# A change to a kernel

A Trainium2 kernel in raw Bass. Each change is traced through the code before it is run; then its result is given, and at the end why.

## The inputs

From the reference program:

~~~python
D_MODEL = 2048
BATCH = 1
SEQ = 256
DEPTH = 1
N_MEM = 256
D_MIX = 2 * D_MODEL
D_SSD = D_MIX // 2
D_SC = D_MIX - D_SSD
SSD_HEADDIM = 64
SSD_HEADS = D_SSD // SSD_HEADDIM
SSD_GROUPS = 4
SSD_STATE = 128
SSD_CONV = 4
SSD_CHUNK = 256
D_XBC = D_SSD + 2 * SSD_GROUPS * SSD_STATE
DT_MIN = 1e-3
DT_MAX = 1e-1
SC_CONV = 3
SC_GROUPS = 16
XA_HEADS = 4
XA_HEADDIM = 128
D_XA = XA_HEADS * XA_HEADDIM
D_FF = ((8 * D_MODEL + 3 * 256 - 1) // (3 * 256)) * 256
NORM_EPS = 1e-5
D_IN_PROJ = D_SSD + D_XBC + SSD_HEADS + 3 * D_SC
IN_SPLITS = [D_SSD,
             D_SSD + D_XBC,
             D_SSD + D_XBC + SSD_HEADS,
             D_SSD + D_XBC + SSD_HEADS + D_SC,
             D_SSD + D_XBC + SSD_HEADS + 2 * D_SC]
D_MIX_2 = D_MODEL
D_POOL = D_MIX_2 // 4
D_HYENA = 3 * D_MIX_2 // 8
D_GMLP = D_MIX_2 - D_POOL - D_HYENA
POOL_WINDOWS = (2, 4, 8, 16)
N_POOL_GROUPS = len(POOL_WINDOWS)
POOL_GROUP_DIM = D_POOL // N_POOL_GROUPS
HYENA_GROUP_DIM = 128
CHUNK = 128
def setup_inputs(seed=0):
    out = dict(first_inputs(seed))
    for name, value in second_inputs(seed + 1).items():
        if name != "x":
            out[name + "_2"] = value
    return out
def setup_inputs(seed=0):
    import zlib
    import numpy as np
    out = dict(_drawn_inputs(seed))
    spreads = {}
    factors = {'ssd_conv_b': 3.171,
     'd_skip': 6.956,
     'ssd_norm': 4.543,
     'sc_norm': 4.616,
     'mem_norm': 8.0,
     'norm_xa': 8.0,
     'norm_ffn': 4.46,
     'pool_b_2': 6.734,
     'hy_short_b_2': 8.0,
     'hy_filt_freq1_2': 8.0,
     'hy_filt_freq2_2': 23.059,
     'gm_ln_g_2': 3.082,
     'gm_ln_b_2': 8.0,
     'ffn_conv_b_2': 5.179,
     'norm_ffn_2': 3.046}
    for name, (base, spread) in spreads.items():
        noise = np.random.default_rng([zlib.crc32(name.encode()), seed]).standard_normal(out[name].shape)
        drawn = base * np.exp(spread * noise) if base else spread * noise
        out[name] = __import__('jax').numpy.asarray(drawn.astype(out[name].dtype))
    for name, factor in factors.items():
        out[name] = (out[name] * factor).astype(out[name].dtype)
    return out
~~~

## The kernel

This version passes the check below. Parts that the changes do not touch are left out, as marked.

~~~python
import concourse.bass as bass
from concourse import mybir
F32 = mybir.dt.float32
F32R = mybir.dt.float32r
ALU = mybir.AluOpType
ACT = mybir.ActivationFunctionType
AX = mybir.AxisListType
D = 2048
FT = 44
UN = 1024
NRAW = 4
NW = 4
AHEAD = 3
SC = 128.0 ** -0.5
PARAMS = [
    ("norm_mix", 16), ("conv_w", 96), ("conv_b", 24), ("ssd_norm", 16), ("d_skip", 16),
    ("sc_w", 48), ("sc_norm", 16), ("mem_norm", 16), ("norm_xa", 16), ("norm_ffn", 16),
    ("norm_final", 16), ("norm_mix_2", 16), ("pool_b", 4), ("pool_scale", 4), ("hy_w", 54),
    ("hy_b", 18), ("hy_skip", 6), ("norm_ffn_2", 16), ("fc_w", 264), ("fc_b", 88),
    ("dt_bias", 1), ("a_log", 1), ("f_b1", 1), ("f_fr1", 1), ("f_b2", 1),
    ("f_fr2", 1), ("rcnt", 64),
]
POFF = {}
# ... lines 24 to 27 left out
NPAR = _o
MAP = {}
# ... lines 30 to 35 left out
NWORDS = _o
class Col:
    def __init__(self, n, kind, i, src, c, groups, X, w, kn, ph, pair):
        self.n, self.kind, self.i, self.src, self.c = n, kind, i, src, c
        self.groups, self.X, self.w, self.kn, self.ph = groups, X, w, kn, ph
        self.pair = n % 2 if pair is None else pair
        self.before = None
class Waits:
    def __init__(self, e):
        self.e, self.passed = e, {}
    def wait_ge(self, sem, n):
        if self.passed.get(id(sem), 0) < n:
            self.e.wait_ge(sem, n)
            self.passed[id(sem)] = n
EVAC = ("k", "u", "c", "b", "bc", "xs", "z", "q", "gate", "up", "hv", "hx1", "hx0", "pool", "gu")
CONV = {"c": 3, "bc": 4, "xs": 4, "hv": 3, "hx1": 3, "hx0": 3, "gate2": 3, "up2": 3}
def columns():
    cols, units = [], []
    def add(kind, i, src, c, groups, X, ph, w=256, kn=4, pair=None, run=True):
        col = Col(len(cols), kind, i, src, c, list(groups), X, w, kn, ph, pair)
        col.before = ([None] + [d for d in cols if d.pair == col.pair])[-1]
        cols.append(col)
        if run:
            units.extend((col, g) for g in col.groups)
        return col
# ... lines 61 to 120 left out
    def turned(kind, chunk, wd, ph):
        for c in range(4):
            add(kind, c, wd, c, [k // 2 for k in chunk[::2]], "F1", ph, w=512, kn=2, pair=c if c > 1 else None)
# ... lines 124 to 139 left out
COLS, UNITS = columns()
NU = len(UNITS)
def of(kind):
    return [c for c in COLS if c.kind == kind]
def convs(col):
    return CONV.get(col.kind + "2" if col.kind in ("gate", "up") and col.ph == 4 else col.kind, 0)
# ... lines 146 to 173 left out
EVN, CVN, RTN, RDN, PREV = tables()
U_OSC = [[c for c in COLS if c.src == "w_osc"][7].last, [c for c in COLS if c.src == "w_osc"][-1].last]
U_OSSD = [c for c in COLS if c.src == "w_ossd"][-1].last
U_X1 = [max(c.last for c in COLS if c.X == "1" and c.ph == ph) for ph in range(5)]
U_O = [c for c in COLS if c.src == "w_o"][-1].last
U_O0 = [c for c in COLS if c.src == "w_o"][0].first
U_DOWN = [[c for c in COLS if c.src == w] for w in ("w_down", "w_down_2")]
U_OUT2 = [c for c in COLS if c.src == "w_out_2"][-1].last
SSD0 = {}
def slot_reader(f, kt):
    if kt < 16:
        return U_O if f == 0 else U_OUT2
    return [c for c in U_DOWN[f] if c.groups[0] * c.kn <= kt - 16 < (c.groups[-1] + 1) * c.kn][-1].last
def schedule():
    at = {}
    def put(s, piece, i):
        at.setdefault(s, []).append((piece, i))
# ... lines 191 to 209 left out
    def root(step, ni, d=(0, 1, 1, 2)):
        put(step, "nfin", ni)
        put(step + d[0], "nroot", ni)
        put(step + d[1], "nfinb", ni)
        put(step + d[2], "nbc", ni)
        put(step + d[3], "ntr", ni)
        put(step + d[3] + 1, "nrs", ni)
    root(10, 0)
    for st in range(2):
# ... lines 219 to 227 left out
    for c in COLS:
# ... lines 229 to 358 left out
        if c.kind == "gate" and c.i == 0:
            s = U_O + 1
            put(s, "fload", 0)
            put(s + 6, "fw3", 0)
            put(s + 5, "fz1m", 0)
            put(s + 9, "fz1", 0)
            put(s + 12, "fz2m", 0)
            put(s + 13, "fz2", 0)
            put(s + 14, "fzs", 0)
            for n in range(6):
                put(s + 16 + 3 * (n // 3), "fhm", n)
                put(s + 17 + 3 * (n // 3) + n % 3 // 2, "fh", n)
            for st in range(2):
                put(s + 22 + st, "fsum", st)
            for n in range(8):
                put(s + 26 + 3 * (n // 4), "fkm", n)
                put(s + 27 + 3 * (n // 4) + n % 4 // 2, "fk", n)
        if c.kind in ("hv", "hx1", "hx0"):
            put(es + 1, "conv", c)
        if c.kind == "hv" and c.i == 0:
            put(c.first, "bload", 0)
        if c.kind == "hx1":
            put(e + 3, "zmul", c)
        if c.kind == "hx1" and c.i == 2:
            for n in range(4):
                put(e + 2 + 2 * (n // 2), "ztm", n)
                put(e + 3 + 2 * (n // 2), "zt", n)
            for n, d in enumerate((4, 4, 6, 6, 6, 6, 8, 8)):
                put(e + d, "zfm", n)
                put(e + d + (2 if n == 5 else 1), "zf", n)
            for n, d in enumerate((9, 11, 14, 16)):
                put(e + d, "zk", n)
            for hf, d in ((0, 13), (1, 18)):
                put(e + d, "zc", hf)
                for i in range(3):
                    put(e + d + 2, "zim", 3 * hf + i)
                    put(e + d + 3 + i // 2, "zi", 3 * hf + i)
        if c.kind == "gv":
            put(e + 1, "vgelu", c)
        if c.kind == "gv" and c.i == 1:
            b = e + 8
            for st in range(2):
                put(b + 2 * st, "ln0", st)
# ... lines 402 to 422 left out
ONE = [(k, 0, m) for k in range(8) for m in range(2)]
EVEN = [(k, i, m) for k in range(4) for i in range(2) for m in range(2)]
HEAD = ([(k, i, m) for m in range(2) for k in range(2) for i in range(2)] + [(2, i, m) for m in range(2) for i in range(2)] +
        EVEN[12:])
TWOS = [(k, i, m) for k in range(4) for m in range(2) for i in range(2)]
OTHER = {"nmm", "nmm2", "ntr", "ntr2", "snt", "bmm", "dt5", "cbm", "ssd0", "ssd3", "sn0", "fz1m", "fz2m", "fhm", "fkm", "ztm", "zfm", "zim",
# ... lines 429 to 442 left out
PLAN = schedule()
STEPS = sorted(PLAN)
ORDER = unit_orders()
XCH = ((0, 2), (2, 4), (4, 8), (8, 12), (12, 16))
def halves(u):
    return 4 * u + 4 if u < 2 else u + 7
def program(nc, T_):
    guards = []
    def sem(name):
        g = nc.semaphore(name)
        guards.append(g)
        return g.__enter__()
    BASE = (nc.sbuf_base + 31) // 32 * 32
    slab = nc.sbuf_tensor("slab", [128, NWORDS + 8], F32)
    slab.__enter__()
    def at(name, words, dt=F32, base=None):
        return nc.alloc_sbuf_tensor_at(name, [128, words], dt, offset=4 * MAP[base or name] + BASE)
    hT = at("hT", 4096)
    X1 = at("X1", 8192, F32R)
    XG = at("XG", 8192, F32R)
# ... lines 463 to 472 left out
    RS = at("RS", 512)
    A = at("A", 13824)
    XM = at("XM", 13824, F32R, base="A")
    pguards = [nc.psum_tensor(f"ps{i}", [128, 512], F32) for i in range(8)]
    banks = [g.__enter__() for g in pguards]
# ... lines 478 to 480 left out
    d_par0, d_par, d_ident, d_mask, d_f1, d_f2, d_b2 = (sem("d_" + n) for n in ("par0", "par", "ident", "mask", "f1", "f2", "b2"))
# ... lines 482 to 487 left out
        "bsh", "bsl", "yh", "yl", "oh", "ol", "ph", "pl", "poh", "pol", "hoh", "hol", "guh", "gul"))
    sq, acc, fold, nmm, nsq, nv = (sem(n) for n in ("sq", "acc", "fold", "nmm", "nsq", "nv"))
    sq2, acc2, fold2, nmm2, fA, fv, hA, hP = (sem(n) for n in ("sq2", "acc2", "fold2", "nmm2", "fA", "fv", "hA", "hP"))
    s_ones, s_pad, s_gg, vc = (sem(n) for n in ("ones", "pad", "gg", "vc"))
    d_tok, tsq, nbc, ntr, nrs = [sem(f"d_tok{i}") for i in range(2)], sem("tsq"), sem("nbc"), sem("ntr"), sem("nrs")
    snb, snt, snc = (sem(n) for n in ("snb", "snt", "snc"))
    cG, bG, bsq, bsqV, gn, brA, br = (sem(n) for n in ("cG", "bG", "bsq", "bsqV", "gn", "brA", "br"))
    dtA, dtV, dtP, xbc, cb, cbv, zs = (sem(n) for n in ("dtA", "dtV", "dtP", "xbc", "cb", "cbv", "zs"))
    d_acs, d_bb = sem("d_acs"), [sem(f"d_bb{i}") for i in range(3)]
    sT, sx, sR, sE, sMg, sMv, sY, s4, s5, sS, s6 = (sem(n) for n in (
        "sT", "sx", "sR", "sE", "sMg", "sMv", "sY", "s4", "s5", "sS", "s6"))
    snm, snA, snv, yv = (sem(n) for n in ("snm", "snA", "snv", "yv"))
    qk, sm, dv, ex, pt, ptc, pv = (sem(n) for n in ("qk", "sm", "dv", "ex", "pt", "ptc", "pv"))
    gs, pr = sem("gs"), sem("pr")
    fP, fV, fl, fsA, fsV = sem("fP"), sem("fV"), sem("fl"), sem("fsA"), sem("fsV")
    zm, zP, zA, zfP, zfA, zfV, zkV, zkG, ziP, ziV, hoV = (sem(n) for n in (
        "zm", "zP", "zA", "zfP", "zfA", "zfV", "zkV", "zkG", "ziP", "ziV", "hoV"))
    vg_s, lnV, lnA, lnG, gP, gV, ug, um = (sem(n) for n in ("vg", "lnV", "lnA", "lnG", "gP", "gV", "ug", "um"))
    pV, pP, p2V = (sem(n) for n in ("pV", "pP", "p2V"))
    htP, htA, og, outA, outV = (sem(n) for n in ("htP", "htA", "og", "outA", "outV"))
    def P(name, i=0, p=128):
        return par[0:p, POFF[name] + i:POFF[name] + i + 1]
    def a_(off, n, p=128):
        return A[0:p, off:off + n]
    def tile(i, n=1):
        return Tt[:, 256 * i:256 * (i + n)]
    def EVb(c, i=0, n=1):
        return tile(2 * (c.n % 2) + i, n)
    def Sb(c, i=0, n=1):
        return tile(4 + 2 * (c.n % 2) + i, n)
    def Rb(c, i):
        k = 2 * (c.n % 2) + i
        return Rt[:, 264 * k:264 * k + 264]
    def hp(q, st):
        return hT[:, 1024 * q + 512 * st:1024 * q + 512 * st + 512]
    def ocol(a, st, n=1):
        return vT[:, 160 + a + st:160 + a + st + n]
    gfin = lambda q: a_(4096 + 512 * q, 512)
    def bank(c, i):
        return banks[2 * c.pair + i]
    def dx(k):
        return d_x[[k < b for a, b in XCH].index(True)]
    def hk(k, n=1):
        return hT[:, k * 256:(k + n) * 256]
    def Xhi(X, k):
        return X[:, k * 512:k * 512 + 256]
    def Xlo(X, k):
        return X[:, k * 512 + 256:k * 512 + 512]
    def rsb(ni):
        i = (ni + 1) % 2
        return RS[:, 256 * i:256 * i + 256]
    memT = a_(8192, 4096)
    tok = lambda st: a_(4096 + 2048 * st, 2048)
    MORD = (0, 1, 2, 3, 12, 13, 14, 15, 4, 5, 6, 7, 8, 9, 10, 11)
# ... lines 542 to 547 left out
    XS = lambda j: a_(2048 + 256 * (j % 8), 256)
    ZS = lambda j: a_(4096 + 256 * (j % 8), 256)
    BT = lambda g: a_(6144 + 256 * g, 256)
    CT = lambda g: a_(7168 + 256 * g, 256)
# ... lines 552 to 559 left out
    bb = lambda q: a_(6400 + 512 * q, 512)
    acs_dram = nc.dram_tensor("acs_rows", (16, 512), F32).ap()
    sacc = lambda g: tile(8 + g % 2)
    srs = lambda g: Rt[:, 264 * (4 + g % 2) + 3:264 * (4 + g % 2) + 259]
    vT = tile(12)
    qT = lambda hd: Gf[:, 3072 + 256 * hd:3328 + 256 * hd]
    Pp = lambda hd: Gf[:, 4096 + 512 * hd:4608 + 512 * hd]
    PT = lambda hd: Gf[:, 6144 + 512 * hd:6656 + 512 * hd]
    st_ = lambda hd, st, i: a_(13312 + 16 * hd + 8 * st + i, 1)
    KS = a_(0, 3072).rearrange("p (m c) -> p m c", m=4)
    Fm, IF = a_(3072, 512), a_(3584, 512)
    dec, w3, hf = a_(5888, 1536), a_(7424, 1536), a_(8960, 3072)
    feat, w1, w2 = a_(12032, 256, 33), a_(12288, 64, 33), a_(12352, 128, 64)
    fz, fk_, fz2 = a_(12480, 256, 64), a_(12736, 256), a_(12992, 256)
    w3h, w3l, fzs = XM[:, 4096:5632], XM[:, 7424:8960], XM[:, 13248:13504]
    zT = lambda e_: a_(5888 + 256 * e_, 256)
    x0 = lambda e_: a_(7424 + 256 * e_, 256)
    vg = lambda e_: a_(8960 + 256 * e_, 256)
    ws, bs, wp = a_(10496, 768), a_(11264, 768), a_(12032, 512)
    ce, cones = a_(12544, 280), a_(12832, 256)
    gain2, zt, vt = Gf[:, 0:1536], Gf[:, 2048:3584], Gf[:, 6656:8192]
    zf = [v.rearrange("p (m c) -> p m c", m=4) for v in (Gf[:, 5120:6656], a_(4096, 1536))]
    zd = lambda h2, q: zt[:, 768 * q + 384 * h2:768 * q + 384 * h2 + 384]
    zta, ztb, ztc = (Gf[:, 3584 + 384 * i:3584 + 384 * i + 384] for i in range(3))
    def norm_of(c):
        return 1 if c.kind == "k" else c.ph + 1 if c.ph else 0
    def ev_done(c):
        if c.kind == "r":
            return rP, RTN[c.n]
        if c.kind == "rn":
            return (acc2, c.i) if c.i < 7 else (nmm2, 1)
        return evD, EVN[c.n]
    def s_done(c):
        n = 2 * c.i + 2
        if c.kind == "rn":
            return (acc, 7 * c.ph + c.i) if c.i < 7 else (nmm, c.ph + 1)
        return {"c": (cG, n), "b": (bG, n), "bc": (xbc, n), "xs": (xbc, n + 8), "gate": (pr, n), "up": (pl, n),
                "hx1": (zm, n), "pool": (pV, 7 * n), "gu": (gul, n)}[c.kind]
# ... lines 598 to 611 left out
    def ev_out(c, i):
        if c.kind == "k":
            return kT(2 * c.i + i)
        if c.kind == "u":
            return Uo[i]
        if c.kind == "z":
            return ZS(2 * c.i + i)
        if c.kind == "q":
            return qT(2 * c.i + i)
        if c.kind != "c" and convs(c):
            return Rb(c, i)[:, 3:259]
        return Sb(c, i)
    def conv_out(c, i):
        if c.kind == "c":
            return Co[i]
        if c.kind == "hv":
            return zT(2 * c.i + i)
        if c.kind == "hx0":
            return x0(2 * c.i + i)
        return Sb(c, i)
    def conv_of(c, i):
        n = 2 * c.i + i
        return {"c": (1, "sc_w", 16, n, None), "bc": (0, "conv_w", 24, 16 + n, "conv_b"), "xs": (0, "conv_w", 24, n, "conv_b"),
                "hv": (2, "hy_w", 18, 12 + n, "hy_b"), "hx1": (2, "hy_w", 18, 6 + n, "hy_b"), "hx0": (2, "hy_w", 18, n, "hy_b"),
                "gate": (2, "fc_w", 88, n - 44, "fc_b"), "up": (2, "fc_w", 88, n, "fc_b")}[c.kind]
    def col_of(ni, a, n=2):
        return vT[:, 64 + 8 * ni + a:64 + 8 * ni + a + n]
    def col2(a):
        return vT[:, 112 + a:114 + a]
    def cols_sn(g, a):
        return vT[:, 120 + 8 * g + a:122 + 8 * g + a]
    def sbank(g):
        return banks[7 if g == 3 else 6]
    def sn_at(g, n):
        if g < 2:
            return 5 * g + n
        return 9 + g if n == 1 else 11 + 4 * (g - 2) + n
    def nbank(ni):
        return banks[4 if ni in (2, 4, 5) else 6]
    def spread(ni):
        return tile(8 if ni == 0 else 10 if ni == 1 else 9)
    def norm_gain(ph, k):
        if ph == 3:
            return gg[:, k:k + 1]
        return P({1: "norm_xa", 2: "norm_ffn", 4: "norm_ffn_2"}[ph], k)
    def sq_of(ni, p, c):
        if p == 0:
            return tile(8, 2)
        return Sb(c, 0, 2) if c else tile(4 + 2 * (p % 2), 2)
    def no(ni):
        return ni - (ni > 1)
    RN = {c.ph + 1: [d for d in COLS if d.kind == "rn" and d.ph == c.ph] for c in of("rn")}
    MEAN = 1.0 / D
    EPS = [1e-5, 1e-5, 1e-5, 1e-5, 1e-5, 1e-6, 1e-6]
    def sync(e):
        w = Waits(e)
        def load(u):
            col, g = UNITS[u]
            r = u % NRAW
            if u >= NRAW:
                w.wait_ge(lo, halves(u - NRAW))
            e.dma_start(raw[:, r * UN:(r + 1) * UN], T_[col.src][col.c, g]).then_inc(d_raw[r], 16)
        def loadx(n):
            a, b = XCH[n]
            e.dma_start(hT[:, 256 * a:256 * b], T_["xT"][:, 256 * a:256 * b]).then_inc(d_x[n], 16)
        col, g = UNITS[0]
        for k in range(2):
            e.dma_start(raw[:, 512 * k:512 * k + 512], T_[col.src][col.c, g][:, 512 * k:512 * k + 512]).then_inc(d_part[k], 16)
            if k == 0:
                loadx(0)
# ... lines 682 to 685 left out
        for s in STEPS:
            for piece, i in PLAN[s]:
# ... lines 688 to 712 left out
                if piece == "fload":
# ... lines 714 to 717 left out
                    for dst, name in ((Fm, "dftF"), (dec, "decay")):
                        e.dma_start(dst, T_[name]).then_inc(d_f2, 16)
                if piece == "gload":
                    w.wait_ge(mm, U_OUT2 + 1)
                    e.dma_start(a_(4096, 2048), T_["gfin"].to_broadcast([128, 2048])).then_inc(d_b2, 16)
                if piece == "bload":
                    w.wait_ge(fl, 6)
                    w.wait_ge(fV, 35)
                    w.wait_ge(mm, U_DOWN[0][-1].last + 1)
                    for dst, name in ((IF, "dftI"), (ws, "gm_ws"), (bs, "gm_bs"), (wp, "pool_w"), (gain2, "gm_gb")):
                        e.dma_start(dst, T_[name]).then_inc(d_b2, 16)
        for st, waits, a, b in ((0, ((outA, 2),), 0, 2), (0, ((outV, 2),), 2, 4), (1, ((outV, 3),), 2, 3), (1, ((outA, 3),), 0, 1),
                                (1, ((outV, 4),), 3, 4)):
# ... lines 731 to 737 left out
    def tensor(e):
# ... lines 739 to 816 left out
        def values(i):
            w.wait_ge(ptc, i + 1)
            w.wait_ge(vc, 2 * (i // 2) + 2)
            for mt in range(2):
                t = e.matmul(banks[4 + i][:, 0:256], vv(mt)[:, 128 * i:128 * i + 128], PT(i)[:, 256 * mt:256 * mt + 256],
                             start=(mt == 0), stop=(mt == 1))
            t.then_inc(pv, 1)
        def turn(dst, src, n=128, p=128):
            return e.transpose(dst, src, ident[0:p, 0:p])
        for s in STEPS:
# ... lines 827 to 839 left out
            for piece, i in PLAN[s]:
# ... lines 841 to 885 left out
                if piece == "bmm":
# ... lines 887 to 890 left out
                    e.matmul(banks[4 + j % 2][:, :], onesr, gsh, start=True, stop=False)
                    e.matmul(banks[4 + j % 2][:, :], onesr, gsl, start=False, stop=True).then_inc(gn, 1)
                if piece == "dt5":
                    w.wait_ge(d_ident, 16)
# ... lines 895 to 900 left out
                if piece == "cbm":
# ... lines 902 to 906 left out
                    e.matmul(b[:, 0:256], BT(i)[:, 0:128], CT(i)[:, 0:256], start=True, stop=True)
                    e.matmul(b[:, 256:384], BT(i)[:, 128:256], CT(i)[:, 128:256], start=True, stop=True).then_inc(cb, 1)
                if piece == "ssd0":
                    tb = banks[4 + i % 2]
# ... lines 911 to 962 left out
                if piece == "fz1m":
                    w.wait_ge(d_f1, 80)
                    w.wait_ge(nrs, 3)
                    e.matmul(banks[4][0:64, 0:256], w1, feat, start=True, stop=True).then_inc(fP, 1)
                if piece == "fz2m":
                    w.wait_ge(fl, 1)
                    e.matmul(banks[4][:, 0:256], w2, fz, start=True, stop=True).then_inc(fP, 1)
                if piece == "fhm":
                    st, c = i // 3, i % 3
                    w.wait_ge(fsV, 2)
                    if st:
                        w.wait_ge(fV, (15, 17, 18)[c])
                    b = banks[4 + c]
                    e.matmul(b[:, :], fzs[:, 128 * st:128 * st + 128], w3h[:, 512 * c:512 * c + 512], start=True, stop=False)
                    e.matmul(b[:, :], fzs[:, 128 * st:128 * st + 128], w3l[:, 512 * c:512 * c + 512], start=False,
                             stop=True).then_inc(fP, 1)
                if piece == "fkm":
                    c, m = i // 4, i % 4
                    w.wait_ge(fV, 27)
                    if c and m % 2:
                        w.wait_ge(fV, 28 + m)
                    elif c:
                        w.wait_ge(fl, 3 + m // 2)
                    src = (dec[:, 768 * (m % 2):768 * (m % 2) + 768], hf[:, 1536 * (m % 2):1536 * (m % 2) + 768])[m // 2]
                    e.matmul(banks[4 + m][:, 0:384], Fm[:, 128 * m:128 * m + 128], src[:, 384 * c:384 * c + 384],
                             start=True, stop=True).then_inc(fP, 1)
                if piece == "ztm":
                    c, st = i // 2, i % 2
                    w.wait_ge(zm, 3 * c + 3)
                    w.wait_ge(fA, 3)
                    w.wait_ge(fV, 35)
                    w.wait_ge(fl, 6)
                    for n in range(3):
                        t = turn(banks[4 + i][:, 128 * n:128 * n + 128], zT(3 * c + n)[:, st::2])
                    t.then_inc(zP, 1)
                if piece == "zfm":
                    h2, m = i // 4, i % 4
                    w.wait_ge(zA, 2 * h2 + 2)
                    if i < 4 and m > 1:
                        w.wait_ge(zA, 4)
                    elif i > 3 and m % 2:
                        w.wait_ge(zfV, m + 1)
                    elif i > 3:
                        w.wait_ge(zfA, m // 2 + 1)
                    e.matmul(banks[4 + m][:, 0:384], Fm[:, 128 * m:128 * m + 128],
                             zt[:, 768 * (m % 2) + 384 * h2:768 * (m % 2) + 384 * h2 + 384], start=True, stop=True).then_inc(zfP, 1)
                if piece == "zim":
                    h2, n = i // 3, i % 3
                    b = banks[4 + n // 2][:, 256 * (n % 2):256 * (n % 2) + 256]
                    w.wait_ge(zkV, 12 * h2 + 12)
                    w.wait_ge(d_b2, 80)
                    w.wait_ge(ziV, 3 * h2)
                    ch = slice(128 * n, 128 * n + 128)
                    for st, parts in ((0, (zf[h2][:, 0, ch], zd(h2, 1)[:, ch])), (1, (zd(h2, 0)[:, ch], zf[h2][:, 2, ch]))):
                        for q in range(2):
                            t = e.matmul(b[:, 128 * st:128 * st + 128], parts[q], IF[:, 256 * st + 128 * q:256 * st + 128 * q + 128],
                                         start=(q == 0), stop=(q == 1))
                    t.then_inc(ziP, 1)
                if piece == "gmm":
                    w.wait_ge(lnG, 2)
                    w.wait_ge(d_b2, 80)
                    w.wait_ge(zfV, 8)
                    w.wait_ge(zfA, 4)
                    if i > 1:
                        w.wait_ge(gV, i - 1)
# ... lines 1028 to 1031 left out
                if piece == "pool1":
                    w.wait_ge(pV, 7 * i + 7)
                    w.wait_ge(ziV, 6)
                    if i > 1:
                        w.wait_ge(p2V, i - 1)
                    e.matmul(banks[4 + i % 2][:, 0:256], wp[:, 128 * i:128 * i + 128], tile(8 + i), start=True, stop=True).then_inc(pP, 1)
    def scalar(e):
        w = Waits(e)
        def copy(out, in_, scale=1.0):
            return e.activation(out, in_, ACT.Copy, scale=scale)
# ... lines 1042 to 1046 left out
        for s in STEPS:
            for piece, i in PLAN[s]:
# ... lines 1049 to 1057 left out
                if piece == "mgain":
                    for k in MORD[i:i + 2]:
                        w.wait_ge(d_part[k // 4], 32 if k < 8 else 16)
                        if 4 <= k < 12:
                            w.wait_ge(yl, 16)
                        copy(Xhi(XM, k), memT[:, k * 256:(k + 1) * 256], P("mem_norm", k)).then_inc(mh, 1)
                if piece == "xgain":
                    w.wait_ge(d_par0, 16)
# ... lines 1066 to 1129 left out
                if piece == "nrs2":
                    w.wait_ge(nmm2, 2)
                    w.wait_ge(evS, EVN[[c for c in COLS if c.src == "w_up"][-1].n])
                    copy(rsb(3), banks[5][:, 256:512]).then_inc(fA, 1)
                if piece == "hscale":
# ... lines 1135 to 1144 left out
                if piece == "osq":
                    for st in range(2):
# ... lines 1147 to 1152 left out
                        if i.c:
                            w.wait_ge(sq, 39 + 2 * i.c + st)
                        e.activation(tile(8 + 2 * st, 2), src, ACT.Square, accum_out=ocol(2 * i.c, st)).then_inc(sq, 1)
                if piece == "opre":
                    w.wait_ge(s_ones, 1)
# ... lines 1158 to 1184 left out
                if piece == "conv":
                    for n in range(2):
# ... lines 1187 to 1196 left out
                        e.activation(conv_out(i, n), Rb(i, n)[:, off:off + 256], ACT.Identity, scale=P(wn, ch),
                                     bias=P(bn, ch) if bn else 0.0).then_inc(cvA, 1)
                if piece == "bsq":
                    j = i.i
# ... lines 1201 to 1214 left out
                if piece == "bsplit":
                    for n in range(2):
                        w.wait_ge(br, 6 * i.i + 5 + n)
                        copy(Xhi(XG, 2 * i.i + n), Vo[n]).then_inc(bsh, 1)
                if piece == "dt0":
                    w.wait_ge(mm, i.last + 1)
# ... lines 1221 to 1295 left out
                if piece == "sn2h":
                    g, n = i
                    w.wait_ge(mm, U_OSC[g // 2] + 1)
                    for k in (4 * g + 2 * n, 4 * g + 2 * n + 1):
                        w.wait_ge(yv, k + 1)
                        copy(Xhi(XG, k), XS(k)).then_inc(yh, 1)
                if piece == "att1":
                    for st in range(2):
# ... lines 1304 to 1309 left out
                if piece == "att6":
                    w.wait_ge(pv, i + 1)
                    w.wait_ge(mm, U_OSSD + 1)
                    copy(Xhi(XG, i), banks[4 + i][:, 0:256]).then_inc(oh, 1)
                if piece == "gsilu":
                    for n in range(2):
                        if convs(i):
                            w.wait_ge(cvV, CVN[i.n] - 1 + n)
                        else:
                            w.wait_ge(evS, EVN[i.n] - 1 + n)
                        e.activation(Sb(i, n), Sb(i, n), ACT.Silu).then_inc(gs, 1)
                if piece == "prodh":
                    for n in range(2):
                        kt = 2 * i.i + n
                        f, k = divmod(kt, FT)
                        w.wait_ge(pr, kt + 1)
                        w.wait_ge(mm, slot_reader(f, k) + 1)
                        copy(Xhi(XG, k % 16), Sb(i, n)).then_inc(ph, 1)
                if piece == "fw3":
                    w.wait_ge(d_f1, 80)
                    copy(w3h, w3).then_inc(fsA, 1)
                if piece == "fzs":
                    w.wait_ge(fl, 2)
                    copy(fzs, fz2).then_inc(fsA, 1)
                if piece == "fz1":
                    w.wait_ge(fV, 7)
                    e.activation(fz, fz, ACT.Sin).then_inc(fl, 1)
                if piece == "fz2":
                    w.wait_ge(fV, 14)
                    e.activation(fz2, fz2, ACT.Sin).then_inc(fl, 1)
                if piece == "fk" and i % 2 == 0:
                    c, m = i // 4, i % 4
                    w.wait_ge(fP, 9 + i)
                    copy(KS[:, 1 + m, 384 * c:384 * c + 384], banks[4 + m][:, 0:384]).then_inc(fl, 1)
                if piece == "zt":
                    c, st = i // 2, i % 2
                    w.wait_ge(zP, i + 1)
                    w.wait_ge(mm, U_DOWN[0][-1].last + 1)
                    copy(zt[:, 768 * st + 384 * c:768 * st + 384 * c + 384], banks[4 + i][:, 0:384]).then_inc(zA, 1)
                if piece == "zf" and i % 2 == 0:
                    h2, m = i // 4, i % 4
                    w.wait_ge(zfP, i + 1)
                    copy(zf[h2][:, 1 + m, :], banks[4 + m][:, 0:384]).then_inc(zfA, 1)
                if piece == "houth":
                    w.wait_ge(ziP, 6)
                    for n in range(2):
                        w.wait_ge(hoV, 2 * i + n + 1)
                        copy(Xhi(XG, 4 + 2 * i + n), x0(2 * i + n)).then_inc(hoh, 1)
                if piece == "vgelu":
                    w.wait_ge(mm, i.last + 1)
                    w.wait_ge(fv, 8)
                    for st in range(2):
                        o = 768 * st + 512 * i.i
                        e.activation(vt[:, o:o + i.w], bank(i, st)[:, 0:i.w], ACT.Gelu_apprx_tanh,
# ... lines 1364 to 1371 left out
                if piece == "umulh":
                    w.wait_ge(ziP, 6)
                    w.wait_ge(gP, 6)
                    for n in range(2):
                        w.wait_ge(um, 2 * i.i + n + 1)
                        copy(Xhi(XG, 10 + 2 * i.i + n), Sb(i, n)).then_inc(guh, 1)
                if piece == "pool2":
                    w.wait_ge(p2V, i + 1)
                    w.wait_ge(lnG, 2)
                    copy(Xhi(XG, i), tile(8 + i)).then_inc(poh, 1)
    def vector(e):
        w = Waits(e)
        def tt(out, a, b, op):
            return e.tensor_tensor(out, a, b, op)
        def ts(out, a, s1, s2, op0, op1=None):
            return e.tensor_scalar(out, a, s1, s2, op0, op1) if op1 is not None else e.tensor_scalar(out, a, s1, s2, op0)
        def stt(out, a, s1, b, op0, op1):
            return e.scalar_tensor_tensor(out, a, s1, b, op0, op1)
        for s in STEPS:
            for piece, i in PLAN[s]:
                if piece == "split0":
                    q = slice(256 * i, 256 * i + 256)
                    w.wait_ge(hi, i + 1)
                    tt(wl[:, q], raw[:, q], wh[:, q].bitcast(F32), ALU.subtract).then_inc(lo, 1)
                if piece == "split":
                    r, b = i % NRAW, i % NW
                    w.wait_ge(hi, halves(i))
                    tt(wl[:, b * UN:(b + 1) * UN], raw[:, r * UN:(r + 1) * UN], wh[:, b * UN:(b + 1) * UN].bitcast(F32),
                       ALU.subtract).then_inc(lo, 1)
                if piece == "mgainl":
                    for k in MORD[i:i + 2]:
                        w.wait_ge(mh, MORD.index(k) + 1)
                        stt(Xlo(XM, k), memT[:, k * 256:(k + 1) * 256], P("mem_norm", k), Xhi(XM, k).bitcast(F32),
                            ALU.mult, ALU.subtract).then_inc(ml, 1)
                if piece == "xgain":
                    w.wait_ge(x1h, i + 1)
                    stt(Xlo(X1, i), hk(i), P("norm_mix", i), Xhi(X1, i).bitcast(F32), ALU.mult, ALU.subtract).then_inc(x1l, 1)
                if piece == "gain":
                    for n in range(2):
                        k = 2 * i.i + n
                        w.wait_ge(x1h, 16 * i.ph + k + 1)
                        stt(Xlo(X1, k), hk(k), norm_gain(i.ph, k), Xhi(X1, k).bitcast(F32), ALU.mult, ALU.subtract).then_inc(x1l, 1)
                if piece == "nsq" and i[1] == 7 and i[0] < 6:
                    ni = i[0]
# ... lines 1416 to 1562 left out
                if piece == "bsql":
                    w.wait_ge(bsq, 2 * i.i + 2)
                    tt(gsl, gsq, gsh.bitcast(F32), ALU.subtract).then_inc(bsqV, 1)
                if piece == "brs":
                    j = i.i
# ... lines 1568 to 1581 left out
                if piece == "bsplit":
                    for n in range(2):
                        k = 2 * i.i + n
                        w.wait_ge(bsh, k + 1)
                        tt(Xlo(XG, k), Vo[n], Xhi(XG, k).bitcast(F32), ALU.subtract).then_inc(bsl, 1)
                if piece == "dt0":
                    x = dtb[0]
# ... lines 1589 to 1598 left out
                if piece == "dt3":
# ... lines 1600 to 1602 left out
                    w.wait_ge(dtV, 5)
                    tt(b4, b1, b4, ALU.subtract).then_inc(dtV, 1)
                    e.reciprocal(b6, b2).then_inc(dtV, 1)
                    w.wait_ge(dtV, 7)
# ... lines 1607 to 1668 left out
                if piece == "sn2l":
                    g, n = i
                    for k in (4 * g + 2 * n, 4 * g + 2 * n + 1):
                        w.wait_ge(yh, k + 1)
                        tt(Xlo(XG, k), XS(k), Xhi(XG, k).bitcast(F32), ALU.subtract).then_inc(yl, 1)
                if piece == "att1":
                    w.wait_ge(qk, i + 1)
# ... lines 1676 to 1687 left out
                if piece == "att6":
                    w.wait_ge(oh, i + 1)
                    tt(Xlo(XG, i), banks[4 + i][:, 0:256], Xhi(XG, i).bitcast(F32), ALU.subtract).then_inc(ol, 1)
                if piece == "prod":
                    c = i
# ... lines 1693 to 1701 left out
                if piece == "prodl":
                    c = i
                    for n in range(2):
                        kt = 2 * c.i + n
                        k = kt % FT
                        w.wait_ge(ph, kt + 1)
                        tt(Xlo(XG, k % 16), Sb(c, n), Xhi(XG, k % 16).bitcast(F32), ALU.subtract).then_inc(pl, 1)
                if piece in ("fz1", "fz2"):
                    z, t0, n = (fz, 0, 64) if piece == "fz1" else (fz2, 7, 128)
                    k = fk_[0:n, :]
                    b, f = ("f_b1", "f_fr1") if piece == "fz1" else ("f_b2", "f_fr2")
                    w.wait_ge(fP, 1 + t0 // 7)
                    ts(z, banks[4][0:n, 0:256], P(b, p=n), P(f, p=n), ALU.add, ALU.mult).then_inc(fV, 1)
                    w.wait_ge(fV, t0 + 1)
                    ts(k, z, 0.15915494309189535, 12582912.0, ALU.mult, ALU.add).then_inc(fV, 1)
                    w.wait_ge(fV, t0 + 2)
                    ts(k, k, -12582912.0, None, ALU.add).then_inc(fV, 1)
                    for m, c in enumerate((6.28125, 0.0019350051879882812, 3.0199159819e-07)):
                        w.wait_ge(fV, t0 + 3 + m)
                        stt(z, k, -c, z, ALU.mult, ALU.add).then_inc(fV, 1)
                    w.wait_ge(fV, t0 + 6)
                    ts(z, z, 3.1415925, -3.1415925, ALU.min, ALU.max).then_inc(fV, 1)
                if piece == "fw3":
                    w.wait_ge(fsA, 1)
                    tt(w3l, w3, w3h.bitcast(F32), ALU.subtract).then_inc(fsV, 1)
                if piece == "fzs":
                    w.wait_ge(fsA, 2)
                    lo_ = fzs[64:128, :]
                    tt(lo_, fz2[64:128, :], lo_.bitcast(F32), ALU.subtract).then_inc(fsV, 1)
                if piece == "fh":
                    st, c = i // 3, i % 3
                    w.wait_ge(fP, 3 + i)
                    w.wait_ge(d_f2, 32)
                    for a, n, d in (((0, 512, 0),), ((0, 256, 512), (256, 256, 0)), ((0, 512, 256),))[c]:
                        o = 1536 * st + 512 * c + a
                        tt(hf[:, o:o + n], banks[4 + c][:, a:a + n], dec[:, 768 * st + d:768 * st + d + n], ALU.mult).then_inc(fV, 1)
                if piece == "fsum":
                    if i == 0:
                        w.wait_ge(fV, 22)
                        e.memset(hf[0:1, 768:1536], 0.0).then_inc(fV, 1)
                    fw, bw = hf[:, 1536 * i:1536 * i + 768], hf[:, 1536 * i + 768:1536 * i + 1536]
                    w.wait_ge(fV, 23)
                    tt(dec[:, 768 * i:768 * i + 768], fw, bw, ALU.add).then_inc(fV, 1)
                    w.wait_ge(fV, 24 + 2 * i)
                    tt(fw, fw, bw, ALU.subtract).then_inc(fV, 1)
                if piece == "fk" and i % 2:
                    c, m = i // 4, i % 4
                    k0, k1 = (KS[:, q, 384 * c:384 * c + 384] for q in (m - 1, m))
                    b = banks[4 + m][:, 0:384]
                    w.wait_ge(fP, 9 + i)
                    w.wait_ge(fl, 3 + i // 2)
                    tt(k0, k1, b, ALU.add).then_inc(fV, 1)
                    if m == 1:
                        tt(k1, k1, b, ALU.subtract).then_inc(fV, 1)
                    else:
                        tt(k1, b, k1, ALU.subtract).then_inc(fV, 1)
                if piece == "bload":
                    w.wait_ge(fV, 35)
                    w.wait_ge(fl, 6)
                    e.memset(cones, 1.0).then_inc(s_gg, 1)
                if piece == "zmul":
                    for n in range(2):
                        k = 2 * i.i + n
                        w.wait_ge(cvV, CVN[i.n] - 1 + n)
                        tt(zT(k), zT(k), Sb(i, n), ALU.mult).then_inc(zm, 1)
                if piece == "zf" and i % 2:
                    h2, m = i // 4, i % 4
                    z0, z1 = zf[h2][:, m - 1, :], zf[h2][:, m, :]
                    b = banks[4 + m][:, 0:384]
                    w.wait_ge(zfP, i + 1)
                    w.wait_ge(zfA, i // 2 + 1)
                    tt(z0, z1, b, ALU.add).then_inc(zfV, 1)
                    if m == 1:
                        tt(z1, z1, b, ALU.subtract).then_inc(zfV, 1)
                    else:
                        tt(z1, b, z1, ALU.subtract).then_inc(zfV, 1)
                if piece == "zk":
                    h2, m = i // 2, i % 2
                    sl, t0 = slice(384 * h2, 384 * h2 + 384), 12 * h2 + 4 * m
                    zr, zi, kr, ki = zf[h2][:, m, :], zf[h2][:, 2 + m, :], KS[:, m, sl], KS[:, 2 + m, sl]
                    w.wait_ge(zfV, 4 * h2 + 4)
                    w.wait_ge(zkV, t0)
                    tt(zta, zr, kr, ALU.mult).then_inc(zkV, 1)
                    tt(ztc, zr, ki, ALU.mult).then_inc(zkV, 1)
                    w.wait_ge(zkG, 2 * i + 1)
                    w.wait_ge(zkV, t0 + 2)
                    tt(zr, zta, ztb, ALU.subtract).then_inc(zkV, 1)
                    w.wait_ge(zkG, 2 * i + 2)
                    tt(zi, zi, ztc, ALU.add).then_inc(zkV, 1)
                if piece == "zc":
                    z = zf[i]
                    w.wait_ge(zkV, 12 * i + 8)
                    tt(zd(i, 0), z[:, 0, :], z[:, 1, :], ALU.subtract).then_inc(zkV, 1)
                    tt(z[:, 0, :], z[:, 0, :], z[:, 1, :], ALU.add).then_inc(zkV, 1)
                    tt(zd(i, 1), z[:, 2, :], z[:, 3, :], ALU.subtract).then_inc(zkV, 1)
                    tt(z[:, 2, :], z[:, 2, :], z[:, 3, :], ALU.add).then_inc(zkV, 1)
                if piece == "zi":
                    n = i % 3
                    o = zT(i).rearrange("p (s q) -> p s q", q=2)
                    y = banks[4 + n // 2][:, 256 * (n % 2):256 * (n % 2) + 256].rearrange("p (q s) -> p s q", q=2)
                    w.wait_ge(ziP, 3 * (i // 3) + 3)
                    w.wait_ge(zm, i + 1)
                    stt(o, o, P("hy_skip", i), y, ALU.mult, ALU.add).then_inc(ziV, 1)
                if piece == "hout":
                    w.wait_ge(cvV, CVN[of("hx0")[i].n])
                    for n in range(2):
                        k = 2 * i + n
                        w.wait_ge(ziV, k + 1)
                        tt(x0(k), x0(k), zT(k), ALU.mult).then_inc(hoV, 1)
                if piece == "houth":
                    for n in range(2):
                        k = 2 * i + n
                        w.wait_ge(hoh, k + 1)
                        tt(Xlo(XG, 4 + k), x0(k), Xhi(XG, 4 + k).bitcast(F32), ALU.subtract).then_inc(hol, 1)
                if piece == "ln0":
                    v = vt[:, 768 * i:768 * i + 768]
# ... lines 1818 to 1826 left out
                if piece == "ln1":
# ... lines 1828 to 1838 left out
                    w.wait_ge(d_b2, 80)
                    stt(v, v, q(12, 1), gain2[:, 0:768], ALU.subtract, ALU.mult).then_inc(lnV, 1)
                    w.wait_ge(lnV, 5 * i + 13)
                    stt(v, v, q(16, 1), gain2[:, 768:1536], ALU.mult, ALU.add).then_inc(lnG, 1)
# ... lines 1843 to 1854 left out
                if piece == "umulh":
                    for n in range(2):
                        k = 2 * i.i + n
                        w.wait_ge(guh, k + 1)
                        tt(Xlo(XG, 10 + k), Sb(i, n), Xhi(XG, 10 + k).bitcast(F32), ALU.subtract).then_inc(gul, 1)
                if piece == "pool0":
                    g, t0 = i, 7 * i
# ... lines 1862 to 1871 left out
                    w.wait_ge(pV, t0 + 3)
                    tt(d, ce[:, 8 + half:264 + half], ce[:, 8 - half:264 - half], ALU.subtract).then_inc(pV, 1)
                    w.wait_ge(pV, t0 + 4)
                    o = POFF["rcnt"] + 16 * g
                    tt(d[:, 0:8], d[:, 0:8], par[:, o:o + 8], ALU.mult).then_inc(pV, 1)
                    tt(d[:, 248:256], d[:, 248:256], par[:, o + 8:o + 16], ALU.mult).then_inc(pV, 1)
                    w.wait_ge(pV, t0 + 6)
                    stt(d, d, 1.0 / (2 * half), s_, ALU.mult, ALU.subtract).then_inc(pV, 1)
                if piece == "pool2":
                    w.wait_ge(pP, i + 1)
                    ts(tile(8 + i), banks[4 + i % 2][:, 0:256], P("pool_b", i), P("pool_scale", i), ALU.add, ALU.mult).then_inc(p2V, 1)
                    w.wait_ge(poh, i + 1)
                    tt(Xlo(XG, i), tile(8 + i), Xhi(XG, i).bitcast(F32), ALU.subtract).then_inc(pol, 1)
                if piece == "ores":
                    c = i
# ... lines 1887 to 1925 left out
    def gpsimd(e):
# ... lines 1927 to 1929 left out
        def add(out, a, b, op=ALU.add):
            return e.tensor_tensor(out, a, b, op)
        for s in STEPS:
            for piece, i in PLAN[s]:
# ... lines 1934 to 1992 left out
                if piece == "zk":
                    h2, m = i // 2, i % 2
                    sl = slice(384 * h2, 384 * h2 + 384)
                    zi, kr, ki = zf[h2][:, 2 + m, :], KS[:, m, sl], KS[:, 2 + m, sl]
                    w.wait_ge(zfV, 4 * h2 + 4)
                    w.wait_ge(zkV, 12 * h2 + 4 * m)
                    add(ztb, zi, ki, ALU.mult).then_inc(zkG, 1)
# ... lines 2000 to 2012 left out
def kernel(**inputs):
# ... lines 2014 to 2018 left out
    I = {k: np.asarray(v) for k, v in inputs.items()}
    def pack(w, n=256, k=4):
        r, c = w.shape
        return np.ascontiguousarray(w.reshape(r // (128 * k), k, 128, c // n, n).transpose(3, 0, 2, 1, 4)).reshape(
            c // n, r // (128 * k), 128, k * n)
    def cols(v):
        return v.reshape(-1, 128).T
    def taps(w):
        return w.reshape(-1, 128).T
    def pad(v):
        o = np.zeros((128, 1), f)
        o[:v.shape[0], 0] = v
        return o
# ... lines 2032 to 2050 left out
    def fm(x):
        return np.ascontiguousarray(x.T.reshape(-1, 128, 256).transpose(1, 0, 2)).reshape(128, -1)
# ... lines 2053 to 2062 left out
    P = {
# ... lines 2064 to 2072 left out
        "f_b2": pad(np.tile(I["hy_filt_b2_2"][0], 2)), "f_fr2": pad(np.tile(I["hy_filt_freq2_2"][0], 2)),
# ... lines 2074 to 2082 left out
    E, O = ang[0:128], ang[128:256]
    def rows(m, k):
        return np.ascontiguousarray(m.astype(f).reshape(k, 128, -1).transpose(1, 0, 2)).reshape(128, -1)
    arr["dftF"] = np.concatenate([np.cos(E), np.cos(O), np.sin(E), np.sin(O)], axis=1).astype(f)
    arr["dftI"] = (np.concatenate([np.cos(E).T, np.sin(E).T, np.cos(O).T, np.sin(O).T], axis=1) / 256).astype(f)
    tt = np.linspace(0.0, 1.0, 256, dtype=f)[:, None]
# ... lines 2089 to 2094 left out
    arr["f_w2"] = np.tile(arr["f_w2"], (1, 2))
# ... lines 2096 to 2101 left out
    T_ = {k: nc.dram_tensor(f"in_{k}", v.shape, mybir.dt.from_np(v.dtype), kind="ExternalInput").ap() for k, v in arr.items()}
    T_["out"] = nc.dram_tensor("out_0", (128, 4096), F32, kind="ExternalOutput").ap()
# ... lines 2104 to 2108 left out
~~~

## The check

Each version is built for the chip and then run in the instruction-level simulator with its race detector on. The run must end, and the outputs must be finite and agree with the reference within bounds. A version can fail by a data race, a semaphore race, a deadlock, NaN or inf, wrong values, a read of memory that it has not written, or a refusal by the build. The simulator fills memory that was never written with NaN and refuses most reads of bytes that still belong to an earlier tile.

## Change 1, to the kernel above

~~~diff
--- before.py
+++ after.py
@@ -371,8 +371,13 @@
             for st in range(2):
                 put(s + 22 + st, "fsum", st)
             for n in range(8):
-                put(s + 26 + 3 * (n // 4), "fkm", n)
-                put(s + 27 + 3 * (n // 4) + n % 4 // 2, "fk", n)
+                put(s + 33 + 3 * (n // 4), "fkm", n)
+                put(s + 34 + 3 * (n // 4) + n % 4 // 2, "fk", n)
+            put(s + 15, "fmh", 0)
+            put(s + 16, "fml", 0)
+            for n in range(4):
+                put(s + 24 + 2 * n, "fsh", n)
+                put(s + 25 + 2 * n, "fsl", n)
         if c.kind in ("hv", "hx1", "hx0"):
             put(es + 1, "conv", c)
         if c.kind == "hv" and c.i == 0:
@@ -383,6 +388,7 @@
             for n in range(4):
                 put(e + 2 + 2 * (n // 2), "ztm", n)
                 put(e + 3 + 2 * (n // 2), "zt", n)
+                put(e + 3 + 2 * (n // 2), "ztl", n)
             for n, d in enumerate((4, 4, 6, 6, 6, 6, 8, 8)):
                 put(e + d, "zfm", n)
                 put(e + d + (2 if n == 5 else 1), "zf", n)
@@ -500,8 +506,8 @@
     qk, sm, dv, ex, pt, ptc, pv = (sem(n) for n in ("qk", "sm", "dv", "ex", "pt", "ptc", "pv"))
     gs, pr = sem("gs"), sem("pr")
     fP, fV, fl, fsA, fsV = sem("fP"), sem("fV"), sem("fl"), sem("fsA"), sem("fsV")
-    zm, zP, zA, zfP, zfA, zfV, zkV, zkG, ziP, ziV, hoV = (sem(n) for n in (
-        "zm", "zP", "zA", "zfP", "zfA", "zfV", "zkV", "zkG", "ziP", "ziV", "hoV"))
+    zm, zP, zA, zV, zfP, zfA, zfV, zkV, zkG, ziP, ziV, hoV = (sem(n) for n in (
+        "zm", "zP", "zA", "zV", "zfP", "zfA", "zfV", "zkV", "zkG", "ziP", "ziV", "hoV"))
     vg_s, lnV, lnA, lnG, gP, gV, ug, um = (sem(n) for n in ("vg", "lnV", "lnA", "lnG", "gP", "gV", "ug", "um"))
     pV, pP, p2V = (sem(n) for n in ("pV", "pP", "p2V"))
     htP, htA, og, outA, outV = (sem(n) for n in ("htP", "htA", "og", "outA", "outV"))
@@ -572,6 +578,13 @@
     feat, w1, w2 = a_(12032, 256, 33), a_(12288, 64, 33), a_(12352, 128, 64)
     fz, fk_, fz2 = a_(12480, 256, 64), a_(12736, 256), a_(12992, 256)
     w3h, w3l, fzs = XM[:, 4096:5632], XM[:, 7424:8960], XM[:, 13248:13504]
+    Fh = lambda m: XM[:, (5632, 13504)[m // 2] + 128 * (m % 2):(5632, 13504)[m // 2] + 128 * (m % 2) + 128]
+    Fl = lambda m: XM[:, 3072 + 128 * m:3200 + 128 * m]
+    FSM = (0, 2, 1, 3)
+    fs_at = lambda m: (5888 if m < 2 else 8960) + (768 if m < 2 else 1536) * (m % 2)
+    fsh = lambda m: XM[:, (4096, 4864, 7424, 8192)[m]:(4096, 4864, 7424, 8192)[m] + 768]
+    fsl = lambda m: XM[:, fs_at(m):fs_at(m) + 768]
+    zth, ztl = XM[:, 8960:10496], XG[:, 2048:3584]
     zT = lambda e_: a_(5888 + 256 * e_, 256)
     x0 = lambda e_: a_(7424 + 256 * e_, 256)
     vg = lambda e_: a_(8960 + 256 * e_, 256)
@@ -978,14 +991,15 @@
                              stop=True).then_inc(fP, 1)
                 if piece == "fkm":
                     c, m = i // 4, i % 4
-                    w.wait_ge(fV, 27)
+                    w.wait_ge(fsV, 7)
                     if c and m % 2:
                         w.wait_ge(fV, 28 + m)
                     elif c:
                         w.wait_ge(fl, 3 + m // 2)
-                    src = (dec[:, 768 * (m % 2):768 * (m % 2) + 768], hf[:, 1536 * (m % 2):1536 * (m % 2) + 768])[m // 2]
-                    e.matmul(banks[4 + m][:, 0:384], Fm[:, 128 * m:128 * m + 128], src[:, 384 * c:384 * c + 384],
-                             start=True, stop=True).then_inc(fP, 1)
+                    b, ch = banks[4 + m][:, 0:384], slice(384 * c, 384 * c + 384)
+                    e.matmul(b, Fh(m), fsh(m)[:, ch], start=True, stop=False)
+                    e.matmul(b, Fh(m), fsl(m)[:, ch], start=False, stop=False)
+                    e.matmul(b, Fl(m), fsh(m)[:, ch], start=False, stop=True).then_inc(fP, 1)
                 if piece == "ztm":
                     c, st = i // 2, i % 2
                     w.wait_ge(zm, 3 * c + 3)
@@ -997,15 +1011,17 @@
                     t.then_inc(zP, 1)
                 if piece == "zfm":
                     h2, m = i // 4, i % 4
-                    w.wait_ge(zA, 2 * h2 + 2)
+                    w.wait_ge(zV, 2 * h2 + 2)
                     if i < 4 and m > 1:
-                        w.wait_ge(zA, 4)
+                        w.wait_ge(zV, 4)
                     elif i > 3 and m % 2:
                         w.wait_ge(zfV, m + 1)
                     elif i > 3:
                         w.wait_ge(zfA, m // 2 + 1)
-                    e.matmul(banks[4 + m][:, 0:384], Fm[:, 128 * m:128 * m + 128],
-                             zt[:, 768 * (m % 2) + 384 * h2:768 * (m % 2) + 384 * h2 + 384], start=True, stop=True).then_inc(zfP, 1)
+                    b, ch = banks[4 + m][:, 0:384], slice(768 * (m % 2) + 384 * h2, 768 * (m % 2) + 384 * h2 + 384)
+                    e.matmul(b, Fh(m), zth[:, ch], start=True, stop=False)
+                    e.matmul(b, Fh(m), ztl[:, ch], start=False, stop=False)
+                    e.matmul(b, Fl(m), zth[:, ch], start=False, stop=True).then_inc(zfP, 1)
                 if piece == "zim":
                     h2, n = i // 3, i % 3
                     b = banks[4 + n // 2][:, 256 * (n % 2):256 * (n % 2) + 256]
@@ -1328,6 +1344,15 @@
                 if piece == "fw3":
                     w.wait_ge(d_f1, 80)
                     copy(w3h, w3).then_inc(fsA, 1)
+                if piece == "fmh":
+                    w.wait_ge(d_f2, 32)
+                    copy(XM[:, 5632:5888], Fm[:, 0:256]).then_inc(fsA, 1)
+                    copy(XM[:, 13504:13760], Fm[:, 256:512]).then_inc(fsA, 1)
+                if piece == "fsh":
+                    m = FSM[i]
+                    w.wait_ge(fP, 8)
+                    w.wait_ge(fV, 24 + i)
+                    copy(fsh(m), a_(fs_at(m), 768)).then_inc(fsA, 1)
                 if piece == "fzs":
                     w.wait_ge(fl, 2)
                     copy(fzs, fz2).then_inc(fsA, 1)
@@ -1345,7 +1370,7 @@
                     c, st = i // 2, i % 2
                     w.wait_ge(zP, i + 1)
                     w.wait_ge(mm, U_DOWN[0][-1].last + 1)
-                    copy(zt[:, 768 * st + 384 * c:768 * st + 384 * c + 384], banks[4 + i][:, 0:384]).then_inc(zA, 1)
+                    copy(zth[:, 768 * st + 384 * c:768 * st + 384 * c + 384], banks[4 + i][:, 0:384]).then_inc(zA, 1)
                 if piece == "zf" and i % 2 == 0:
                     h2, m = i // 4, i % 4
                     w.wait_ge(zfP, i + 1)
@@ -1728,6 +1753,17 @@
                     w.wait_ge(fsA, 2)
                     lo_ = fzs[64:128, :]
                     tt(lo_, fz2[64:128, :], lo_.bitcast(F32), ALU.subtract).then_inc(fsV, 1)
+                if piece == "fml":
+                    for m in (0, 2):
+                        w.wait_ge(fsA, 3 + m // 2)
+                        o = 3072 + 128 * m
+                        h_ = (5632, 13504)[m // 2]
+                        t = tt(XM[:, o:o + 256], a_(o, 256), a_(h_, 256), ALU.subtract)
+                    t.then_inc(fsV, 1)
+                if piece == "fsl":
+                    m = FSM[i]
+                    w.wait_ge(fsA, 5 + i)
+                    tt(fsl(m), a_(fs_at(m), 768), fsh(m).bitcast(F32), ALU.subtract).then_inc(fsV, 1)
                 if piece == "fh":
                     st, c = i // 3, i % 3
                     w.wait_ge(fP, 3 + i)
@@ -1764,6 +1800,10 @@
                         k = 2 * i.i + n
                         w.wait_ge(cvV, CVN[i.n] - 1 + n)
                         tt(zT(k), zT(k), Sb(i, n), ALU.mult).then_inc(zm, 1)
+                if piece == "ztl":
+                    o = 768 * (i % 2) + 384 * (i // 2)
+                    w.wait_ge(zA, i + 1)
+                    tt(ztl[:, o:o + 384], banks[4 + i][:, 0:384], zth[:, o:o + 384].bitcast(F32), ALU.subtract).then_inc(zV, 1)
                 if piece == "zf" and i % 2:
                     h2, m = i // 4, i % 4
                     z0, z1 = zf[h2][:, m - 1, :], zf[h2][:, m, :]
~~~

### Trace

1. The diff, hunk by hunk.
- Schedule: `fkm`/`fk` move 7 steps later. `fmh` is put at s+15, `fml` at s+16, `fsh` at s+24+2n, `fsl` at s+25+2n, and `ztl` beside `zt`.
- One semaphore, `zV`, is added.
- New views are `Fh` (words 5632–5888 and 13504–13760), `Fl` (3072–3584), `fsh` (4096, 4864, 7424, 8192, 768 words each), `fsl` in place (5888, 6656, 8960, 10496), `zth` (XM 8960–10496) and `ztl` (XG 2048–3584).
- Tensor: `fkm` and `zfm` become three F32R matmuls each, waiting on `fsV` 7 and on `zV`.
- Scalar: `fmh` and `fsh` are new, and `zt` writes `zth`.
- Vector: `fml`, `fsl` and `ztl` are new.

2. `fsA` counts. On scalar, `fw3` (s+6) gives 1, `fzs` (s+14) gives 2, `fmh` (s+15) gives 3 and 4, and `fsh` gives 5 to 8. Vector waits 1 in `fw3`, 2 in `fzs`, `3 + m // 2` = 3 and 4 in `fml`, and `5 + i` = 5 to 8 in `fsl`. All increments come from one engine in that order, so each wait names one increment.

3. `fsV` counts. `fw3` gives 1, `fzs` 2, `fml` 3 (one increment over two instructions), `fsl` 4 to 7. `fhm` still waits 2, which is `fzs`. Does the first, unincremented `fml` subtract escape? The Trainium skill gives VectorE as a strict FIFO. The increment of the second subtract and four later waited `fsl` instructions lie between it and `fkm`, whose wait is `fsV` 7.

4. `fV` counts for `fsh`. `fz1` and `fz2` make 14. `fh` adds 1, 2 and 1 per `st`, so 4 × 2 gives 22. The memset gives 23. `fsum` 0 writes dec[0:768] at 24 and hf[0:768] at 25; `fsum` 1 writes dec[768:] at 26 and hf[1536:2304] at 27. `FSM = (0, 2, 1, 3)` with `w.wait_ge(fV, 24 + i)`: i=0 reads 5888 after 24; i=1 (m=2) reads 8960 after 25; i=2 (m=1) reads 6656 after 26; i=3 (m=3) reads 10496 after 27. Each matches its writer.

5. Do the `fsh` destinations hit live data? 4096–5632 is `w3h` and 7424–8960 is `w3l`, both read by six `fhm`. `fP` is 2 after `fz2m` and 8 after the last `fhm`, so `w.wait_ge(fP, 8)` covers them. `w3` itself was consumed by the in-place `w3l` subtract before.

6. `fsl` in place. It reads and writes the same addresses elementwise, after `fsA` 5+i, which follows the scalar read of those bytes. `fsum` reads of dec and hf are earlier on vector, and the second `fsum` subtract at `st` does not read dec. The `bw` halves of hf are untouched.

7. `Fm` to `Fh`/`Fl`. `fmh` waits `d_f2` 32, both DMAs (16 each). `fml` with m=0 takes o=3072 against 5632; m=2 takes o=3328 against 13504; each is 256 wide. `Fl(3)` ends at 3584, where `IF` begins. Remaining readers of the unsplit `Fm` are only `fkm` and `zfm`, both changed.

8. Do the `Fh` bytes survive until `zfm`? 5632–5888 lies between `zf[1]` (ending 5632) and `zT` (starting 5888). 13504–13760 lies past `fzs` (ending 13504) and inside the 13824 words of A; `cones` ends at 13088 and attention's `st_` at 13376. Other uses in the left-out lines cannot be settled, and no printed line writes there.

9. `fkm` operands. Old sources were dec for m=0,1 and hf for m=2,3 with stride 1536; `fs_at` gives 5888, 6656, 8960, 10496, the same four. Stationary is 128 columns, moving is 384, output is 384 words in one bank, all operands F32R written through F32R views. Flags are start on the first and stop on the third. The increment is on the last, so `fP` still rises once per piece and `9 + i` in `fk` holds (9 to 16).

10. Banks in `fkm`. For c=0, banks 4 to 6 were emptied by `fh` (`fV` 22), and `fsV` 7 implies `fV` 27, so the dropped wait is covered. For c=1 the `fV` 28+m and `fl` 3+m//2 waits stay. Does the shift to s+33..s+38 meet another user of banks 4–7? The printed column rule uses banks 0–3 unless `pair` is 2 or 3, as in `turned`. The first feed-forward columns themselves are left out; its `rn` columns have the 256-wide index form, and `fk` waits are unchanged.

11. Deadlock. Tensor at s+33 needs vector's `fsl` at s+31, which needs scalar at s+30, which needs `fP` 8 from tensor by s+20 and `fV` 27 from s+23. Every edge points backward in steps. In the `zt` step, vector waits for scalar's `zA`, and scalar waits for `zP` from the tensor's step before.

12. `bload` and later overwrites. `fsh`/`fsl` are read by eight `fkm`. `bload` waits `fl` 6 and `fV` 35, meaning all eight evacuated, before it writes `ws` at 10496. `x0` at 7424 now covers `fsh(2)`, `fsh(3)`; the `conv` waits are left out. However, `hx0` values come from column matmuls issued after `fkm`, and the Trainium skill states matmuls complete in program order, so an evacuation of `hx0` follows the `fkm` reads.

13. `zth` at 8960–10496. Its earlier content is `fsl(2)` and part of hf. Scalar waits `zP`, and `ztm` waited `fV` 35 and `fl` 6. It ends exactly where `ws` starts. `vg` shares it; `gmm` waits `zfV` 8 and `zfA` 4, so results of `gmm` come after every `zfm`. The lines that fill `vg` are left out.

14. `ztl` at XG 2048–3584. The waits in `pool2` (`lnG` 2) and `houth` (`ziP` 6) suggest that `Gf` shares XG, which would put `ztl` exactly on the old `zt`. Then `zc` writes `zd(0, *)` over the h2=0 columns after `zkV` 8, hence after `zfV` 4 and the four h2=0 `zfm`. The h2=1 columns are separate. `zta` starts at 3584. If they do not alias, there is no overlap with `zd` at all. Down-projection reads are ended by scalar's `mm` wait, passed on by `zA`.

15. `zV` counts and banks. `ztl` i gives i+1 after `zA` i+1. Scalar and vector read bank 4+i one after the other. `zfm` 0,1 wait `zV` 2, so banks 4,5 are free and the c=0 halves written. `zfm` 2,3 wait 4, so banks 6,7 are free. `zfm` 4–7 wait 4 and keep their `zfV`/`zfA` waits. For m=1, h2=0, `ch` is 768–1152, which `zt` 1 writes.

16. Legality. VectorE's `ztl` has one PSUM input and one SBUF input; other new vector operands are full 128-partition SBUF from partition 0. Values: hi·hi, hi·lo and lo·hi keep all but the lo·lo term.

17. Weighing. Every count and overlap traced closes. The riskiest new access is `fsh` writing over `w3h`/`w3l`, closed by `w.wait_ge(fP, 8)`; next is `ztl` sharing bytes with `zd`, closed by the `zkV` wait in `zc`. What remains is unseen use of 5632–5888 or 13504–13760. The forecast is that the version passes.

Verdict before the run: it passes the check (chance of passing: 86 in 100).

### Result

The version read memory that it had not written, or went out of bounds.

~~~text
RuntimeError: Attempt to read data for sbuf tensor A_63 (id: 21) accessed memory that's potentially conflicting with
  - XM_64 (line 465, 
~~~

## Trying a fix

The message, cut after `(line 465, `, refuses a read through `A_63` of bytes that conflict with `XM_64`. Line 465 is the shared allocation line in `at`, not the read. `fmh` writes words 5632 to 5888 and 13504 to 13760 through `XM`. After `fsA` 3 and 4, `fml` reads these same words as `a_(h_, 256)`, through `A`, though they now belong to `XM`. The change's line `t = tt(XM[:, o:o + 256], a_(o, 256), a_(h_, 256), ALU.subtract)` sets it off. The order is sound; the view is wrong. `w3l`, `lo_`, `fsl` and `ztl` read their high parts through the writing view with `bitcast(F32)`, and `fml` must too. The minuend `a_(o, 256)` still holds the DMA's data under `A`, so it stays. No other printed line added by the change has this slip.

~~~diff
--- before.py
+++ after.py
@@ -1759,5 +1759,5 @@
                         o = 3072 + 128 * m
                         h_ = (5632, 13504)[m // 2]
-                        t = tt(XM[:, o:o + 256], a_(o, 256), a_(h_, 256), ALU.subtract)
+                        t = tt(XM[:, o:o + 256], a_(o, 256), XM[:, h_:h_ + 256].bitcast(F32), ALU.subtract)
                     t.then_inc(fsV, 1)
                 if piece == "fsl":
~~~

Both `fml` subtractions now read the high part through `XM`, its writer, at the same addresses and width, so the refused read disappears. No count or space total changes. The first subtraction still raises no semaphore and relies on VectorE's order before `fsV` 7; the race detector may object to that. Unseen uses of 5632 to 5888 or 13504 to 13760 are the other risk. The in-place writes follow `w3l`, so a pass is more likely. Chance of passing: 79 in 100.

The patched version passed the check.

The run confirms the view named in `fml` as the only obstacle to passing. The patch only quiets the check: address, width, waits and arithmetic stay the same, so the program does what it did before, and nothing is given up (not run on a chip). The feared objection to the unincremented first subtraction did not appear. No further place to mend shows in the printed lines.

## Why change 1 failed

The rule is the checker's: bytes belong to the tensor name that last wrote them, and most reads under an overlapping name are refused, even where `XM = at("XM", 13824, F32R, base="A")` makes the offsets equal. Before the change, `fw3` and `fzs` kept to it with `w3h.bitcast(F32)` and `lo_.bitcast(F32)`. By this aliasing a chip would read the same bits (not run on a chip).

The trace in hindsight. Step 7 passed over the fault. It followed `fml` ("m=0 takes o=3072 against 5632; m=2 takes o=3328 against 13504") and compared only words and widths. It never asked under which name the words were last written. Step 16 passed the operands on partitions and memory alone.

The printed code showed the convention in the old `fw3` and `fzs`, and the diff kept it in `fsl` and `ztl`. Setting `fml` beside any of these would have shown the odd operand.

Step 8 also claims that no printed line writes 5632–5888. `gload` writes `a_(4096, 2048)`, which covers 4096–6144, and `ZS` reaches 5632 at j % 8 = 6. `gload` waits for `mm` to reach `U_OUT2 + 1`, and the patched version passed, so the claim was false but hid no fault that the check found. Step 6 speaks of `fsum` reads of dec, but `fsum` only writes dec. The reads of dec on vector are those in `fh`, which also come earlier, so nothing hung on the slip. The forecast of a pass in step 17 was wrong. The run showed no second fault.

To carry over. When a change touches a buffer with overlapping tensor names, check for every read under which name those words were last written. Equal offsets and a correct wait do not satisfy this checker.
